# A change to a kernel

A Trainium2 kernel in Tile. Each change is traced through the code before it is run; then its result is given, and at the end why.

## The inputs

From the reference program:

~~~python
D_MODEL = 1024
BATCH = 1
SEQ = 512
DEPTH = 2
PLE_DIM = 256
N_MIXERS = 4
GROUP_W = 256
MIX_W = N_MIXERS * GROUP_W
EPS = 1e-6
CONV_K = 4
RET_HEADS = 4
RET_HD = GROUP_W // RET_HEADS
RET_CHUNK = 128
ROPE_BASE = 10000.0
LRU_BLOCKS = 4
LRU_BW = GROUP_W // LRU_BLOCKS
LRU_C = 8.0
S5_GW = 16
S5_GROUPS = GROUP_W // S5_GW
S5_STATE = 64
GDN_HEADS = 4
GDN_HD = GROUP_W // GDN_HEADS
GDN_CHUNK = 64
PEER_HEADS = 8
PEER_NKEYS = 128
PEER_N = PEER_NKEYS * PEER_NKEYS
PEER_DKEY = 128
PEER_HALF = PEER_DKEY // 2
PEER_TOPK = 16
PEER_BLOCK = 128
IN_SIZES = (GROUP_W, GROUP_W, GROUP_W, GROUP_W,
            GROUP_W, GROUP_W,
            GROUP_W,
            3 * GROUP_W, GDN_HEADS, GDN_HEADS, GROUP_W)
IN_W = sum(IN_SIZES)
IN_SPLITS = [int(c) for c in np.cumsum(IN_SIZES)[:-1]]
kernel_name = 'hybrid_retention_rglru_s5_gdn_peer'
~~~

The reference program's inputs, by name, type and shape:

~~~text
x: float32 [1, 512, 1024]
p: float32 [2, 1, 512, 256]
positions: int32 [1, 512]
mix_norm: float32 [2, 1024]
w_in: float32 [2, 1024, 2824]
ret_gn: float32 [2, 256]
lru_conv_w: float32 [2, 4, 256]
lru_conv_b: float32 [2, 256]
lru_w_a: float32 [2, 4, 64, 64]
lru_b_a: float32 [2, 256]
lru_w_x: float32 [2, 4, 64, 64]
lru_b_x: float32 [2, 256]
lru_lambda: float32 [2, 256]
s5_a_re: float32 [2, 16, 64]
s5_a_im: float32 [2, 16, 64]
s5_b_re: float32 [2, 16, 64, 16]
s5_b_im: float32 [2, 16, 64, 16]
s5_c_re: float32 [2, 16, 16, 64]
s5_c_im: float32 [2, 16, 16, 64]
s5_d: float32 [2, 256]
s5_log_dt: float32 [2, 16]
s5_glu_w: float32 [2, 256, 512]
s5_glu_b: float32 [2, 512]
gdn_conv_w: float32 [2, 4, 768]
gdn_a_log: float32 [2, 4]
gdn_dt_bias: float32 [2, 4]
gdn_norm: float32 [2, 64]
branch_norm: float32 [2, 4, 256]
w_out: float32 [2, 1024, 1024]
ffn_norm: float32 [2, 1024]
peer_wq: float32 [2, 1024, 1024]
peer_subkeys: float32 [2, 8, 2, 128, 64]
peer_u: float32 [2, 16384, 1024]
peer_v: float32 [2, 16384, 1024]
ple_norm: float32 [2, 1024]
ple_wg: float32 [2, 1024, 1024]
ple_wp: float32 [2, 256, 1024]
final_norm: float32 [1024]
~~~

## The kernel

This version passes the check below. Parts that the changes do not touch are left out, as marked.

~~~python
import math
from contextlib import ExitStack
import numpy as np
import concourse.bass as bass
import concourse.tile as tile
from concourse import mybir
from concourse._compat import with_exitstack
F32 = mybir.dt.float32
F32R = mybir.dt.float32r
I32 = mybir.dt.int32
U32 = mybir.dt.uint32
BF16 = mybir.dt.bfloat16
F16 = mybir.dt.float16
AF = mybir.ActivationFunctionType
ALU = mybir.AluOpType
AX = mybir.AxisListType
PSUM = bass.MemoryType.PSUM
DRAM = bass.MemoryType.DRAM
P = 128
T = 512
NTB = 4
D = 1024
KD = 8
L = 2
EPS = 1e-6
TWO_PI = 2.0 * math.pi
# ... lines 27 to 29 left out
    def __init__(self):
        self.off = {}
        self.parts = []
        self.n = 0
    def add(self, name, a):
        a = np.asarray(a, dtype=np.float32)
        assert a.shape[0] == P, (name, a.shape)
        self.off[name] = (self.n, a.shape[1:])
        flat = a.reshape(P, -1)
        self.parts.append(flat)
        self.n += flat.shape[1]
    def pack(self):
        return np.ascontiguousarray(np.concatenate(self.parts, axis=1))
def view(tl, fields, name):
    o, shp = fields[name]
    n = int(np.prod(shp)) if shp else 1
    ap = tl[:, o : o + n]
    if len(shp) == 2:
        ap = ap.rearrange("p (a b) -> p a b", a=shp[0])
    elif len(shp) == 3:
        ap = ap.rearrange("p (a b c) -> p a b c", a=shp[0], b=shp[1])
    elif len(shp) == 4:
        ap = ap.rearrange("p (a b c d) -> p a b c d", a=shp[0], b=shp[1], c=shp[2])
    return ap
# ... lines 54 to 64 left out
    lv = []
# ... lines 66 to 78 left out
LAMBDA_CD = [float((1.0 - 2.0 ** (-5.0 - h)) ** 128) for h in range(4)]
def col(v, n):
    return np.asarray(v).reshape(n, P).T
def rep(v):
    v = np.asarray(v).reshape(-1)
    return np.broadcast_to(v, (P, v.size))
def gain_vec(inp):
    f = Fields()
    for l in range(L):
        for k, n in (("mixg", "mix_norm"), ("ffng", "ffn_norm"), ("pleg", "ple_norm"), ("bng", "branch_norm")):
            f.add(k + str(l), col(np.asarray(inp[n])[l], 8))
    return f
# ... lines 91 to 111 left out
    def l2(a):
        a = np.broadcast_to(a[:, None, :], (16, 16, 64)) if a.ndim == 2 else a.transpose(0, 2, 1)
        return a.reshape(2, 8, 16, 64).transpose(1, 2, 0, 3).reshape(P, 128)
# ... lines 115 to 123 left out
def host_arrays(inp):
    A = {}
# ... lines 126 to 157 left out
    A = {k: np.ascontiguousarray(v) for k, v in A.items()}
    lay = {"a": ca.off, "b": cb.off, "g": gf.off, "l": lf[0].off, "s": sf[0].off}
    return A, lay
def drain(*gens):
    live = [[g, w] for g, w in gens]
    while live:
        for e in list(live):
            for _ in range(e[1]):
                try:
                    next(e[0])
                except StopIteration:
                    live.remove(e)
                    break
def banks(pp, tag, bufs):
    return lambda: pp.tile([P, T], F32, name="ps_" + tag, tag=tag, bufs=bufs)
class Z:
    def at(self, kd):
        return self.hi[:, kd, :], self.lo[:, kd, :]
class Mixed:
    def __init__(self, pool):
        self.pool, self.s, self.f = pool, {}, {}
    def tile(self, kc, part, dt):
        n = "zm%d%d" % (kc, part)
        return self.pool.tile([P, 2, T], dt, name=n, tag=n)
    def spare(self, kc, part):
        if (kc, part) not in self.s:
            self.s[kc, part] = self.tile(kc, part, F32)
        return self.s[kc, part]
    def at(self, kd):
        kc = kd // 2 * 2
        if kc not in self.f:
            self.f[kc] = [self.tile(kc, i, F32R) for i in range(2)]
        return [t[:, kd - kc, :] for t in self.f[kc]]
def ncols(f):
    return sum(int(np.prod(s)) for _, s in f.values())
class Ker:
    def __init__(self, ctx, tc, ap, lay):
# ... lines 195 to 197 left out
        self.V, self.A, self.G, self.PE = nc.vector, nc.scalar, nc.gpsimd, nc.tensor
        self.main = ctx.enter_context(tc.tile_pool(name="main", bufs=1))
        m = self.main
        self.ca = m.tile([P, ncols(lay["a"])], F32, name="ca")
        self.gv = m.tile([P, ncols(lay["g"])], F32, name="gv")
        self.pos = m.tile([P, NTB], I32, name="pos")
# ... lines 204 to 206 left out
    def load_consts(self):
        nc = self.nc
        nc.sync.dma_start(self.ca, self.ap["consts_a"])
        nc.sync.dma_start(self.gv, self.ap["gains"])
        nc.sync.dma_start(self.pos, self.ap["posT"])
        self.ident = self.c("ident")
    def c(self, n):
        if n in self.lay["a"]:
            return view(self.ca, self.lay["a"], n)
        return view(self.cb, self.lay["b"], n)
    def gain(self, n, l):
        return view(self.gv, self.lay["g"], n + str(l))
    def pool(self, c, n, side=None, **k):
        self.uid += 1
        k.setdefault("bufs", 1)
        if k.get("space") != DRAM:
            k["reuse_waits"] = "tile"
            if side:
                k["side"] = side
        return c.enter_context(self.tc.tile_pool(name="%s%d" % (n, self.uid), **k))
    def open_h(self, src, side):
        self.hctx = ExitStack()
        p = self.pool(self.hctx, "hp", side)
        self.h = p.tile([P, NTB, D], F32, name="h")
        for cs in (slice(0, 512), slice(512, 1024)):
            for tb in range(NTB):
                self.nc.sync.dma_start(self.h[:, tb, cs], src[tb * P : (tb + 1) * P, cs])
    def close_h(self):
        self.hctx.close()
        self.h = None
    def open_z(self, side):
# ... lines 238 to 240 left out
        z.hi = p.tile([P, KD, T], F32R, name="zhi")
        z.lo = p.tile([P, KD, T], F32R, name="zlo")
        z.rb = p.tile([P, T], F32, name="zrb")
        z.ss = p.tile([P, NTB, 4], F32, name="zss")
        z.s1 = p.tile([P, NTB], F32, name="zs1")
        z.rs = p.tile([P, NTB], F32, name="zrs")
        z.rsh = p.tile([P, NTB], F32, name="zrsh")
        z.pool, z.ctx = p, c
        return z
    def load_mix(self, pool, l):
        self.cb = pool.tile([P, ncols(self.lay["b"])], F32, name="cb")
        self.vec = pool.tile([P, ncols(self.lay["l"])], F32, name="vec")
        self.nc.sync.dma_start(self.vec, self.ap["lvec"][l])
        self.nc.sync.dma_start(self.cb, self.ap["consts_b"])
    def vv(self, n):
        return view(self.vec, self.lay["l"], n)
    def rsqrt(self, pool, out, x, n, tag):
        V = self.V
        y = out
        t = pool.tile([P, n], F32, name="rsq_t", tag=tag + "t")
        V.tensor_scalar(y.bitcast(I32), x.bitcast(I32), -0.5, 1597463007.0, op0=ALU.mult, op1=ALU.add)
        for _ in range(3):
            V.tensor_tensor(t, y, y, op=ALU.mult)
            V.scalar_tensor_tensor(t, t, -0.5, x, op0=ALU.mult, op1=ALU.mult)
            V.scalar_tensor_tensor(y, t, 1.5, y, op0=ALU.add, op1=ALU.mult)
    def reduce(self, x, g):
        self.V.tensor_reduce(g, x, axis=AX.X, op=ALU.add)
    def tt(self, out, a, b, op, eng=None):
        (eng or self.V).tensor_tensor(out, a, b, op=op)
    def mul(self, out, a, b, eng=None):
        (eng or self.V).tensor_tensor(out, a, b, op=ALU.mult)
    def add(self, out, a, b, eng=None):
        (eng or self.V).tensor_tensor(out, a, b, op=ALU.add)
    def sub(self, out, a, b, eng=None):
        (eng or self.V).tensor_tensor(out, a, b, op=ALU.subtract)
    def stt(self, out, a, s, b, op0, op1):
        self.V.scalar_tensor_tensor(out, a, s, b, op0=op0, op1=op1)
    def act(self, out, x, f, **k):
        self.A.activation(out, x, f, **k)
    def mm(self, out, l, r, start=True, stop=True):
        self.PE.matmul(out, l, r, start=start, stop=stop)
    def split(self, hi, lo, x, lo_eng=None):
        self.A.copy(hi, x)
        (lo_eng or self.V).tensor_tensor(lo, x, hi.bitcast(F32), op=ALU.subtract)
    def group3(self, out, lh, ll, rh, rl, first, last):
        self.mm(out, lh, rh, first, False)
        self.mm(out, lh, rl, False, False)
        self.mm(out, ll, rh, False, last)
    def z_cols(self, z, gain, i, bank, pool, squares=True):
        for kd in (2 * i, 2 * i + 1):
            ps = bank()
            for tb in range(NTB):
                self.PE.transpose(ps[:, tb * P : (tb + 1) * P], self.h[:, tb, kd * P : (kd + 1) * P], self.ident)
            self.act(z.hi[:, kd, :], ps, AF.Copy, scale=gain[:, kd : kd + 1])
            self.stt(z.lo[:, kd, :], ps, gain[:, kd : kd + 1], z.hi[:, kd, :].bitcast(F32), ALU.mult, ALU.subtract)
        if squares:
            for tb in range(NTB):
                sq = pool.tile([P, 256], F32, name="zsq", tag="zsq", bufs=1)
                self.act(sq, self.h[:, tb, 256 * i : 256 * i + 256], AF.Square, accum_out=z.ss[:, tb, i : i + 1])
    def z_all(self, z, gain, bank, pool):
        for i in range(4):
            self.z_cols(z, gain, i, bank, pool, False)
        for tb in range(NTB):
            sq = pool.tile([P, D], F32, name="zsqa", tag="zsqa")
            self.act(sq, self.h[:, tb, :], AF.Square, accum_out=z.s1[:, tb : tb + 1])
        self.z_scale(z, bank, pool, False)
    def z_scale(self, z, bank, pool, parts=True):
        V = self.V
# ... lines 309 to 313 left out
        ps = bank()
        for tb in range(NTB):
            b = pool.tile([P, P], F32, name="zbc", tag="zbc", bufs=2)
            V.tensor_copy(b, z.rs[:, tb : tb + 1].to_broadcast([P, P]))
            self.mm(ps[:, tb * P : (tb + 1) * P], b, self.ident)
        self.act(z.rb, ps, AF.Copy)
    WR = 2
    def proj(self, z, wap, blocks, pool, bank, wmax=256, lo_eng=None, per=2):
        nc = self.nc
        raws, sp = {}, {}
        NB = len(blocks)
        def load(x):
            i, hf = divmod(x, 2)
            if i >= NB:
                return
            c0, n = blocks[i][:2]
            r = pool.tile([P, 4, wmax], F32, name="wraw", tag="wraw", bufs=self.WR)
            nc.sync.dma_start(r[:, :, :n], wap[512 * hf : 512 * hf + 512, c0 : c0 + n].rearrange("(k p) c -> p k c", p=P))
            raws[x] = r
        def spl(x):
            if x // 2 >= NB:
                return
            n = blocks[x // 2][1]
            hi = pool.tile([P, 4, wmax], F32R, name="whi", tag="whi", bufs=3)
            lo = pool.tile([P, 4, wmax], F32R, name="wlo", tag="wlo", bufs=3)
            self.split(hi[:, :, :n], lo[:, :, :n], raws.pop(x)[:, :, :n], lo_eng)
            sp[x] = (hi, lo)
            load(x + self.WR)
# ... lines 342 to 347 left out
        for i, (c0, n, kind, cons) in enumerate(blocks):
            nj = n // P if kind == "C" else NTB
            for j in range(nj):
                ps = bank()
                for kd in range(KD):
# ... lines 353 to 356 left out
                    if kind == "C":
                        cs = slice(j * P, (j + 1) * P)
                        self.group3(ps, hi[:, cs], lo[:, cs], zh, zl, f, e)
                    else:
                        zs = slice(j * P, (j + 1) * P)
                        self.group3(ps[:, :n], zh[:, zs], zl[:, zs], hi[:, :n], lo[:, :n], f, e)
                    if kd == 3 and j == nj - 1:
                        spl(2 * i + 3)
                    if e:
                        cons(j, ps)
                        if j == 0:
                            spl(2 * i + 2)
                    if (kd + 1) % (per if kind == "C" else 2 * per) == 0:
                        yield
    def softplus(self, pool, out, x, n, tag):
        V = self.V
        e = pool.tile([P, n], F32, name="sp_e", tag=tag + "e")
        z = pool.tile([P, n], F32, name="sp_z", tag=tag + "z")
        z2 = pool.tile([P, n], F32, name="sp_z2", tag=tag + "z2")
        q = pool.tile([P, n], F32, name="sp_q", tag=tag + "q")
        self.stt(e, x, -1.0, x, ALU.mult, ALU.max)
        self.act(e, e, AF.Exp, scale=-1.0)
        V.tensor_scalar(z, e, 2.0, None, op0=ALU.add)
        V.reciprocal(z, z)
# ... lines 381 to 388 left out
    def conv(self, out, ps, w, b=None):
        if b is None:
            self.V.tensor_scalar(out, ps, w[:, 3:4], None, op0=ALU.mult)
        else:
            self.V.tensor_scalar(out, ps, w[:, 3:4], b, op0=ALU.mult, op1=ALU.add)
        for s in (1, 2, 3):
            self.stt(out[:, s:], ps[:, : T - s], w[:, 3 - s : 4 - s], out[:, s:], ALU.mult, ALU.add)
    def d_alloc(self, pool, cpool):
        self.dc = cpool.tile([P, 6, T], F32, name="dc")
        self.dba = pool.tile([P, NTB, 8], F32, name="dba")
        self.sdg = pool.tile([P, NTB, 256], F32, name="sdg")
    def scaled(self, ps):
        x = self.cvpool.tile([P, T], F32, name="cvx", tag="cvx", bufs=1)
        self.mul(x, ps, self.z.rb)
        return x
    def d_cons_qkv(self, b0):
        def f(j, ps):
            b = b0 + j
            y = self.dc[:, b, :]
            self.conv(y, self.scaled(ps), self.vv("gdn_cw")[:, b, :])
            self.act(y, y, AF.Silu)
        return f
    def d_cons_g(self, tb, ps):
        rs = self.z.rs[:, tb : tb + 1]
        self.V.tensor_scalar(self.dba[:, tb, :], ps[:, 0:8], rs, None, op0=ALU.mult)
        self.act(self.sdg[:, tb, :], ps[:, 8:264], AF.Silu, scale=rs)
    def gen_D(self, pool, sp, bank):
        c = self.c
        V, G, A = self.V, self.G, self.A
        H = 4
        t16 = lambda n: pool.tile([P, NTB, H], F32, name=n)
        f16 = lambda t: t.rearrange("p a b -> p (a b)")
        bc = lambda t, n: t.unsqueeze(2).to_broadcast([P, t.shape[1], n])
        r4 = lambda t: t.rearrange("p (a b) -> p a b", a=4)
        fl = lambda t: t.rearrange("p a b -> p (a b)")
        beta, la, eg, es = t16("dbeta"), t16("dla"), t16("deg"), t16("des")
        xx = t16("dxx")
        ea = pool.tile([P, H], F32, name="dea")
        self.act(beta, self.dba[:, :, 0:4], AF.Tanh, scale=0.5)
        V.tensor_scalar(beta, beta, 0.5, 0.5, op0=ALU.mult, op1=ALU.add)
        self.act(ea, self.vv("gdn_alog"), AF.Exp)
        self.add(xx, self.dba[:, :, 4:8], self.vv("gdn_dtb").unsqueeze(1).to_broadcast([P, NTB, H]))
        self.softplus(pool, f16(la), f16(xx), 16, "dsp")
        self.stt(la, la, -1.0, ea.unsqueeze(1).to_broadcast([P, NTB, H]), ALU.mult, ALU.mult)
        yield
        ps = bank()
        self.mm(ps[:, 0:16], c("tri"), f16(la))
        self.mm(ps[:, 16:32], c("mEE")[:, 0], f16(la))
        for i in range(8):
            lab = pool.tile([P, 2, 64], F32, name="dlab", tag="dlab", bufs=2)
            G.tensor_copy(lab, f16(la)[:, 2 * i : 2 * i + 2].unsqueeze(2).to_broadcast([P, 2, 64]))
            self.mm(ps[:, 32 + 2 * i : 34 + 2 * i], fl(lab), c("blkind"))
        cdb = pool.tile([P, NTB, 2, 2], F32, name="dcdb")
        self.act(f16(eg), ps[:, 0:16], AF.Exp)
        self.act(f16(es), ps[:, 16:32], AF.Exp)
        self.act(cdb.rearrange("p a b c -> p (a b c)"), ps[:, 32:48], AF.Exp)
        yield
        S = pool.tile([P, 2, P], F32, name="dS")
# ... lines 447 to 449 left out
        ss, rs = pool.tile([P, NTB, 8], F32, name="dss"), pool.tile([P, NTB, 8], F32, name="drs")
        sc = pool.tile([P, 6, NTB, H], F32, name="dsc")
        qks, vbs = [], []
        for tb in range(NTB):
            ts = slice(tb * P, (tb + 1) * P)
            qk = sp.tile([P, 8, 64], F32, name="dqk", tag="dqk", bufs=4)
            vb = pool.tile([P, 256], F32, name="dvb", tag="dvb", bufs=4)
            ps = bank()
            for b in range(4):
                self.PE.transpose(ps[:, b * P : (b + 1) * P], self.dc[:, b, ts], self.ident)
            self.act(fl(qk), ps, AF.Copy)
            sq = sp.tile([P, 8, 64], F32, name="dsq", tag="dnk", bufs=2)
            G.tensor_tensor(sq, qk, qk, op=ALU.mult)
# ... lines 463 to 465 left out
            for b in range(2):
                self.PE.transpose(ps2[:, b * P : (b + 1) * P], self.dc[:, 4 + b, ts], self.ident)
            self.mul(r4(vb), r4(ps2[:, 0:256]), bc(beta[:, tb, :], 64))
            qks.append(qk)
# ... lines 470 to 481 left out
        def prep(tb):
            qk, vb = qks[tb], vbs[tb]
            t4 = lambda n, s: pool.tile([P] + s, F32, name=n, tag=n, bufs=4)
            kT = t4("dkT", [4, 2, P])
            kbg, kde = t4("dkbg", [256]), t4("dkde", [256])
            for hf in range(2):
                nk = sp.tile([P, 2, 256], F32, name="dnk", tag="dnk", bufs=2)
# ... lines 489 to 492 left out
                for i in range(2):
                    for b in range(2):
                        self.PE.transpose(ps[:, (2 * i + b) * P : (2 * i + b + 1) * P], nk[:, i, b * P : (b + 1) * P], self.ident)
                self.act(kT[:, 2 * hf : 2 * hf + 2].rearrange("p a b c -> p (a b c)"), ps, AF.Copy)
                yield
            self.mul(r4(kbg), qk[:, 4:8, :], bc(sc[:, 2, tb], 64), G)
# ... lines 499 to 501 left out
        def inverse(tb, hp):
            kT, kbg, kde, vb = tk[tb]
            fl2 = lambda t: t.rearrange("p a b c -> p (a b c)")
            la2 = la[:, tb, 2 * hp : 2 * hp + 2].unsqueeze(2).to_broadcast([P, 2, P])
            m2 = lambda a: a.unsqueeze(1).to_broadcast([P, 2, P])
            m4 = lambda n: c(n).unsqueeze(2).to_broadcast([P, 2, 2, P])
            quad = lambda n, b=4: pool.tile([P, 2, 2, P], F32, name=n, tag=n, bufs=b)
            pr = [slice(0, 64), slice(64, 128)]
            lam = quad("dX")
            self.mul(lam[:, 0], m2(c("mEE")[:, 0]), la2, G)
            self.mul(lam[:, 1], m2(c("tri")), la2, G)
            E = quad("dE")
            aT = pool.tile([P, 2, P], F32, name="daT", tag="daT", bufs=8)
            ps = bank()
            self.mm(ps[:, 0:256], c("tri"), fl(lam[:, 0]))
            self.mm(ps[:, 256:512], c("mEE")[:, 0], fl(lam[:, 1]))
            self.act(fl2(E), ps, AF.Exp)
            yield
            self.mul(aT, E[:, 1], m2(c("tri")), G)
            self.mul(E, E, m4("mEE"), G)
            for h in range(2):
                ps = bank()
                kn, kb, qn = kT[pr[h], 0, hp], kT[pr[h], 1, hp], kT[pr[h], 2, hp]
                self.mm(ps[:, 0:128], kb, kn)
                self.mm(ps[:, 128:256], kn, kb)
                self.mm(ps[:, 256:384], kn, qn)
                self.mul(E[:, :, h], ps[:, 0:256].rearrange("p (a b) -> p a b", a=2), E[:, :, h])
                self.mul(aT[:, h], ps[:, 256:384], aT[:, h])
            yield
            X = quad("dX")
            self.mul(X, E, m4("nlv"))
            self.add(X, X, self.ident.unsqueeze(1).unsqueeze(1).to_broadcast([P, 2, 2, P]), G)
            Tm, Mm, Lm = X[:, 0], X[:, 1], E[:, 0]
            yield
            for lv in range(5):
                ps = bank()
                for h in range(2):
                    self.mm(ps[:, h * P : (h + 1) * P], Lm[:, h, :], Mm[:, h, :])
                AT = pool.tile([P, 2, P], F32, name="dAT", tag="dAT", bufs=4)
                self.mul(AT, ps[:, 0:256].rearrange("p (a b) -> p a b", a=2), m2(c("lvT")[:, lv]))
                yield
                ps = bank()
                for h in range(2):
                    if lv < 4:
                        self.mm(ps[:, h * P : (h + 1) * P], AT[:, h, :], Tm[:, h, :])
                    self.mm(ps[:, 256 + h * P : 256 + (h + 1) * P], Tm[:, h, :], AT[:, h, :])
                if lv < 4:
                    self.sub(fl2(X), fl2(X), ps)
                else:
                    self.sub(fl(Mm), fl(Mm), ps[:, 256:512])
                yield
            U = pool.tile([P, P], F32, name="dU", tag="dU", bufs=6)
            wT = pool.tile([P, P], F32, name="dwT", tag="dwT", bufs=6)
            ps = bank()
            for h in range(2):
                hs = slice(128 * hp + 64 * h, 128 * hp + 64 * h + 64)
                self.mm(ps[:, 64 * h : 64 * h + 64], Mm[:, h, :], vb[:, hs])
                self.mm(ps[pr[h], 128:256], kbg[:, hs], Mm[:, h, :])
            self.act(U, ps[:, 0:128], AF.Copy)
            self.act(wT, ps[:, 128:256], AF.Copy)
            res[tb, hp] = (U, wT, aT)
            yield
        def state(tb, hp):
            kT, kbg, kde, vb = tk[tb]
            U, wT, aT = res[tb, hp]
            pr = [slice(0, 64), slice(64, 128)]
            hc = slice(128 * hp, 128 * hp + 128)
            vn = pool.tile([P, P], F32, name="dvn", tag="dvn", bufs=2)
            G.memset(vn[64:128, :], 0.0)
            for c2 in range(2):
                rw = pr[c2]
                ps = bank()
                self.mm(ps[rw, 0:128], wT[:, rw], S[:, hp, :])
                self.sub(vn[rw, :], U[rw, :], ps[rw, 0:128])
                yield
                ps = bank()
# ... lines 578 to 580 left out
                for h in range(2):
                    self.mm(ps2[rw, pr[h]], aT[:, h, rw], vn[:, pr[h]], False, h == 1)
                for h in range(2):
                    self.stt(S[pr[h], hp, pr[h]], S[pr[h], hp, pr[h]], cdb[pr[h], tb, hp, c2 : c2 + 1], ps[pr[h], pr[h]], ALU.mult, ALU.add)
                self.act(self.oD[rw, tb, hc], ps2[rw, 0:128], AF.Copy)
                yield
        def both(*gs):
            live = list(gs)
            while live:
                for g in list(live):
                    try:
                        next(g)
                    except StopIteration:
                        live.remove(g)
                        continue
                    yield
        def st(tb):
            yield from both(state(tb, 0), state(tb, 1))
        def seq(*gs):
            for g in gs:
                yield from g
# ... lines 602 to 604 left out
        def tail(t0, n):
# ... lines 606 to 608 left out
            sq = fl(pool.tile([P, 2, P], F32, name="dsqo", tag="dAT", bufs=4)).unsqueeze(1)
            sm = lambda k, w: pool.tile([P, w], F32, name=k, tag=k + str(n), bufs=2)
# ... lines 611 to 615 left out
            yield
            self.mul(o16, o16, r16.unsqueeze(2).to_broadcast([P, m, 64]))
            self.mul(o, o, sg)
            for t in range(n):
# ... lines 620 to 623 left out
            for t in range(n):
                self.act(o[:, t], o[:, t], AF.Copy, scale=r1[:, t : t + 1])
            yield
            for j in range(2):
                ps = bank()
                for t in range(n):
                    self.PE.transpose(ps[:, t * P : (t + 1) * P], o[:, t, j * P : (j + 1) * P], self.ident)
                g = self.gain("bng", self.l)[:, 6 + j : 7 + j]
                cs = slice(t0 * P, (t0 + n) * P)
                zh, zl = self.zm.at(6 + j)
                self.act(zh[:, cs], ps[:, : n * P], AF.Copy, scale=g)
                self.stt(zl[:, cs], ps[:, : n * P], g, zh[:, cs].bitcast(F32), ALU.mult, ALU.subtract)
                yield
        sg = self.sdg.rearrange("p t (h e) -> p (t h) e", e=64)
        self.mul(sg, sg, self.vv("gdn_norm").unsqueeze(1).to_broadcast([P, 16, 64]), G)
        yield from both(inverse(2, 0), inverse(2, 1), inverse(3, 0), inverse(3, 1), seq(st(0), st(1)))
        yield from both(st(2), tail(0, 1))
        yield from both(st(3), seq(tail(1, 1), tail(2, 1)))
        yield from tail(3, 1)
    def sincos(self, pool, sn, cs, ang, n, tag):
        V = self.V
        k = pool.tile([P, n], F32, name="scK", tag=tag)
        V.tensor_scalar(k, ang, 1.0 / TWO_PI, 12582912.0, op0=ALU.mult, op1=ALU.add)
        V.tensor_scalar(k, k, 12582912.0, None, op0=ALU.subtract)
        self.stt(cs, k, -CW1, ang, ALU.mult, ALU.add)
        self.stt(cs, k, -CW2, cs, ALU.mult, ALU.add)
        V.tensor_scalar(cs, cs, 3.1415925, -3.1415925, op0=ALU.min, op1=ALU.max)
        self.act(sn, cs, AF.Sin)
        self.stt(cs, cs, -1.0, cs, ALU.mult, ALU.min)
        V.tensor_scalar(cs, cs, 0.5 * math.pi, None, op0=ALU.add)
        self.act(cs, cs, AF.Sin)
    def rope_tables(self, dst, pool):
        self.rsin = dst.tile([P, NTB, 32], F32, name="rsin")
        self.rcos = dst.tile([P, NTB, 32], F32, name="rcos")
        fl = lambda t: t.rearrange("p a b -> p (a b)")
        pf = pool.tile([P, NTB], F32, name="posf")
        ang = pool.tile([P, NTB, 32], F32, name="ropea")
        self.V.tensor_copy(pf, self.pos)
        for tb in range(NTB):
            self.V.tensor_scalar(ang[:, tb, :], self.c("invf"), pf[:, tb : tb + 1], None, op0=ALU.mult)
        self.sincos(pool, fl(self.rsin), fl(self.rcos), fl(ang), 128, "ropek")
    def a_alloc(self, pool):
        self.aq = pool.tile([P, NTB, 256], F32, name="aq")
        self.ak = pool.tile([P, NTB, 256], F32, name="ak")
        self.av = pool.tile([P, NTB, 256], F32, name="av")
        self.ag = pool.tile([P, NTB, 256], F32, name="ag")
    def a_cons(self, what):
        def f(tb, ps):
# ... lines 672 to 675 left out
            dst = {"q": self.aq, "k": self.ak, "v": self.av}[what][:, tb, :]
            self.act(dst, ps[:, :256], AF.Copy, scale=rs)
            if what == "v":
                return
            V, G = self.V, self.G
            x = dst.rearrange("p (a b c) -> p a b c", a=4, b=2)
            t1, t2 = x[:, :, 0, :], x[:, :, 1, :]
            cs = self.rcos[:, tb].unsqueeze(1).to_broadcast([P, 4, 32])
            sn = self.rsin[:, tb].unsqueeze(1).to_broadcast([P, 4, 32])
            m = [self.cvpool.tile([P, 4, 32], F32, name="am%d" % i, tag="am%d" % i, bufs=1) for i in range(4)]
            self.mul(m[0], t1, cs)
            self.mul(m[1], t2, sn, G)
            self.mul(m[2], t1, sn)
            self.mul(m[3], t2, cs, G)
            self.sub(t1, m[0], m[1])
            self.add(t2, m[2], m[3], G)
        return f
    def gen_A(self, pool, bank, out):
        V, G, c = self.V, self.G, self.c
        r4 = lambda t: t.rearrange("p (a b) -> p a b", a=4)
        fl = lambda t: t.rearrange("p a b -> p (a b)")
        pr = [slice(0, 64), slice(64, 128)]
        S = pool.tile([P, 2, P], F32, name="aS")
        V.memset(S, 0.0)
        for tb in range(NTB):
            kd = pool.tile([P, 256], F32, name="akd", tag="akd", bufs=2)
            self.mul(r4(kd), r4(self.ak[:, tb]), c("kdec").unsqueeze(2).to_broadcast([P, 4, 64]), G)
            ps = bank()
            for b in range(4):
                self.PE.transpose(ps[:, b * P : (b + 1) * P], (self.aq, self.ak)[b // 2][:, tb, (b % 2) * P : (b % 2 + 1) * P], self.ident)
            qkT = self.zm.spare(0, 0)[:, tb % 2, :].rearrange("p (a b) -> p a b", a=4)
            self.act(fl(qkT), ps, AF.Copy)
            yield
            sT = self.zm.spare(0, 1)[:, tb % 2, :].rearrange("p (a b) -> p a b", a=4)
# ... lines 710 to 720 left out
            for h in range(4):
                self.mm(po[:, 64 * h : 64 * h + 64], sT[:, h, :], self.av[:, tb, 64 * h : 64 * h + 64])
            self.mul(r4(out[:, tb]), r4(ps[:, 0:256]), c("qdec").unsqueeze(2).to_broadcast([P, 4, 64]))
            self.add(out[:, tb], out[:, tb], po[:, 0:256])
            if tb < NTB - 1:
# ... lines 726 to 730 left out
        mu = pool.tile([P, 16], F32, name="amu")
        va = pool.tile([P, 16], F32, name="ava")
        rs = pool.tile([P, 16], F32, name="ars")
        sq = self.zm.spare(0, 1).rearrange("p a (b c) -> p (a b) c", c=64)
        b16 = lambda t: t.unsqueeze(2).to_broadcast([P, 16, 64])
        self.reduce(o16, mu)
        V.tensor_scalar(mu, mu, 1.0 / 64, None, op0=ALU.mult)
        self.sub(o16, o16, b16(mu))
        self.act(sq, o16, AF.Square)
        self.reduce(sq, va)
        V.tensor_scalar(va, va, 1.0 / 64, EPS, op0=ALU.mult, op1=ALU.add)
        self.rsqrt(pool, rs, va, 16, "a16")
        self.mul(o16, o16, b16(rs))
        self.mul(self.ag, self.ag, self.vv("retgn").unsqueeze(1).to_broadcast([P, NTB, 256]), G)
        yield
        self.mul(out, out, self.ag, G)
        yield
    def b_alloc(self, pool):
        self.xb = pool.tile([P, 2, T], F32, name="xb")
        self.lg = pool.tile([P, 2, T], F32, name="lg")
    def b_cons_x(self, j, ps):
        self.conv(self.xb[:, j, :], self.scaled(ps), self.vv("lru_cw")[:, j, :], self.vv("lru_cb")[:, j : j + 1])
    def b_cons_g(self, j, ps):
        self.mul(self.lg[:, j, :], ps, self.z.rb)
    def gen_B(self, l, pool, bank, y):
        V, G = self.V, self.G
        w = pool.tile([P, 2, 2, P], F32, name="lruw")
        self.nc.sync.dma_start(w, self.ap["lru_w"][l])
        t2 = lambda n: pool.tile([P, 2], F32, name=n)
# ... lines 760 to 768 left out
        one = lambda n: pool.tile([P, T], F32, name=n, tag=n)
        for j in range(2):
# ... lines 771 to 777 left out
            self.act(it, ps, AF.Tanh, scale=0.5, bias=bx[:, j : j + 1])
            self.act(a[:, j], rt, AF.Exp, scale=nc8[:, j : j + 1], bias=nc8[:, j : j + 1])
            self.act(th[:, j], rt, AF.Tanh, scale=c8[:, j : j + 1], bias=c8[:, j : j + 1])
            yield
# ... lines 782 to 794 left out
    def finish_B(self, pool, bank, y):
        V = self.V
        sq = self.zm.spare(2, 1)
        self.act(sq, y, AF.Square)
        ones = pool.tile([P, P], F32, name="bones")
        V.memset(ones, 1.0)
        ps = bank()
# ... lines 802 to 804 left out
        ss = pool.tile([P, NTB], F32, name="bss")
        rs = pool.tile([P, NTB], F32, name="brs")
# ... lines 807 to 809 left out
        ps = bank()
        for tb in range(NTB):
            rb = pool.tile([P, P], F32, name="brb", tag="brb", bufs=2)
            V.tensor_scalar(rb, ones, rs[:, tb : tb + 1], None, op0=ALU.mult)
            self.mm(ps[:, tb * P : (tb + 1) * P], rb, self.ident)
        yield
        for j in range(2):
# ... lines 817 to 822 left out
    def finish_T(self, pool, bank, o, kc, tag):
        V = self.V
        ss = pool.tile([P, NTB], F32, name="fss" + tag)
        rs = pool.tile([P, NTB], F32, name="frs" + tag)
        sq = pool.tile([P, 256], F32, name="fsq", tag="fsq")
# ... lines 828 to 843 left out
    def c_alloc(self, pool):
        self.su = pool.tile([P, 2, T], F32, name="su")
    def c_cons(self, j, ps):
        self.mul(self.su[:, j, :], ps, self.z.rb)
    TOFF = [int(v) for v in np.cumsum([0, 2048, 2560, 1024, 2048, 8])]
    def c_views(self, p):
        self.W2 = p[0].rearrange("p (k b r g n) -> p k b r g n", k=4, b=2, r=2, g=2)
        self.CA = p[1].rearrange("p (r q j c) -> p r q j c", r=2, q=8, j=5)
        self.Kb = p[2].rearrange("p (b j c) -> p b j c", b=2, j=4)
        self.E4 = p[3].rearrange("p (r q m) -> p r q m", r=2, q=8)
        self.r4 = p[4]
    def c_load(self, pool, Td):
        p = []
        for i in range(5):
            t = pool.tile([P, self.TOFF[i + 1] - self.TOFF[i]], F32, name="s5t%d" % i, tag="s5t%d" % i)
            self.nc.sync.dma_start(t, Td[:, self.TOFF[i] : self.TOFF[i + 1]])
            p.append(t)
        self.c_views(p)
    def cmul(self, orr, oi, ar, ai, br, bi, t1, t2, eng=None, conj=False):
        self.mul(t1, ar, br)
        self.mul(t2, ai, bi)
        (self.add if conj else self.sub)(orr, t1, t2)
        self.mul(t1, ar, bi, eng)
        self.mul(t2, ai, br, eng)
        (self.sub if conj else self.add)(oi, t1, t2, eng)
    def gen_Cprep(self, l, pool, bank, Td):
        V, G, nc = self.V, self.G, self.nc
        nv = ncols(self.lay["s"])
        raw = pool.tile([P, max(nv, 1024)], F32, name="s5raw", tag="s5raw")
        nc.sync.dma_start(raw, self.ap["s5vec"][l])
        fv = lambda n: view(raw, self.lay["s"], n)
        par = pool.tile([P, 2], F32, name="s5par")
        o = self.lay["b"]["par"][0]
        nc.sync.dma_start(par, self.ap["consts_b"][:, o : o + 2])
        vec = pool.tile([P, 2], F32, name="s5dv")
        o = self.lay["l"]["s5d"][0]
        nc.sync.dma_start(vec, self.ap["lvec"][l][:, o : o + 2])
        N = 136
        t = lambda n, s=[N]: pool.tile([P] + s, F32, name=n)
        p = [pool.tile([P, self.TOFF[i + 1] - self.TOFF[i]], F32, name="s5p%d" % i, tag="s5p%d" % i) for i in range(2)]
# ... lines 884 to 960 left out
        p.append(pool.tile([P, max(nv, 1024)], F32, name="s5p2", tag="s5raw")[:, 0:1024])
# ... lines 962 to 983 left out
        p.append(pool.tile([P, 2048], F32, name="s5p3", tag="s5p0"))
# ... lines 985 to 1000 left out
    def gen_C(self, l, pool, bank, out):
        V, G, nc = self.V, self.G, self.nc
        gw = pool.tile([P, 2, 512], F32, name="gluw")
        nc.sync.dma_start(gw, self.ap["glu_w"][l].rearrange("(k p) c -> p k c", p=P))
        D0 = pool.tile([P, 8, P], F32, name="sD0", tag="sD0")
# ... lines 1006 to 1008 left out
        X = [sp8(4, 0), sp8(4, 1)]
        s1, s2 = (pool.tile([P, 2, T], F32, name=n) for n in ("sx1", "sx2"))
        v8 = lambda t: t.rearrange("p a (b c) -> p (a b) c", b=4)
        xms = v8(s1).rearrange("p (a b) c -> p a b c", a=2)
        fl = lambda t: t.rearrange("p a b -> p (a b)")
# ... lines 1014 to 1030 left out
        Z = pool.tile([P, 2, 8, P], F32, name="sZ", tag="s5t0")
# ... lines 1032 to 1060 left out
        zbs = pool.tile([P, 2, T], F32, name="szb", tag="sD0")
# ... lines 1062 to 1072 left out
    PS, PG = 2000, 2000
    GS = 32768.0
    NA = 52
    CLEN = [16, 8, 5, 4, 3, 2, 2, 2] + [1] * 8
    def u_mm(self, z, bank, hi, lo, out, per=KD):
        ps = bank()
        for kd in range(KD):
            self.group3(ps, hi[:, kd, :], lo[:, kd, :], z.hi[:, kd, :], z.lo[:, kd, :], kd == 0, kd == KD - 1)
            if (kd + 1) % per == 0 and kd < KD - 1:
                yield
        self.mul(out, ps, z.rb)
        self.act(out, out, AF.Gelu_apprx_tanh)
    def gen_ahead(self, l, z, pool, bank, Ad):
        nc = self.nc
        raws, sp = {}, {}
        def load(a):
            if a < self.NA:
                raws[a] = pool.tile([P, KD, P], F32, name="uraw", tag="uraw", bufs=2)
                nc.sync.dma_start(raws[a], self.ap["uT"][l, a])
        def spl(a):
            if a < self.NA:
                hi = pool.tile([P, KD, P], F32R, name="uhi", tag="uhi", bufs=2)
                lo = pool.tile([P, KD, P], F32R, name="ulo", tag="ulo", bufs=2)
                self.split(hi, lo, raws.pop(a), self.G)
                sp[a] = (hi, lo)
# ... lines 1098 to 1101 left out
        for a in range(self.NA):
            load(a + 2)
            spl(a + 1)
            o = pool.tile([P, T], F32, name="aout", tag="aout", bufs=2)
# ... lines 1106 to 1108 left out
    def top16(self, pool, val, idx, src, n):
        V = self.V
        tmp = pool.tile([P, P], F32, name="tk_tmp", tag="tk_tmp", bufs=2)
        V.max(val(0), src)
        V.max_index(idx(0), val(0), src)
        V.match_replace(tmp[:, :n], val(0), src, -3.0e38)
        V.max(val(1), tmp[:, :n])
        V.max_index(idx(1), val(1), tmp[:, :n])
    def topk_tables(self, pool):
        G = self.G
        starts = np.cumsum([0] + self.CLEN)
        self.t_start = pool.tile([P, 16, P], BF16, name="t_start")
        self.t_len = pool.tile([P, 16, P], BF16, name="t_len")
        self.t_row = pool.tile([P, 16, P], BF16, name="t_row")
        for a in range(16):
            G.memset(self.t_start[:, a], float(starts[a]))
            G.memset(self.t_len[:, a], float(self.CLEN[a - 1]) if a else 0.0)
            G.memset(self.t_row[:, a], float(a))
        self.t_iota = pool.tile([P, P, 8], BF16, name="t_iota")
        self.V.tensor_copy(self.t_iota, self.c("iota").unsqueeze(2).to_broadcast([P, P, 8]))
    def gen_select(self, pool, rpool, bank_s, qT, subT, tb, res):
        V, G = self.V, self.G
        H = 8
        starts = np.cumsum([0] + self.CLEN)
        ts = slice(tb * P, (tb + 1) * P)
        t2 = lambda n, s, d=F32, b=1: pool.tile([P] + s, d, name=n, tag=n, bufs=b)
        fl = lambda t: t.rearrange("p a b -> p (a b)")
# ... lines 1136 to 1183 left out
        def tree(x, out, eng):
            n = 16
            while n > 2:
                n //= 2
                eng.tensor_tensor(x[:, 0:n], x[:, 0 : 2 * n : 2], x[:, 1 : 2 * n : 2], op=ALU.add)
            eng.tensor_tensor(out, x[:, 0], x[:, 1], op=ALU.add)
        M = t2("tM", [16, P], BF16)
        W = t2("tW", [16, P], BF16)
# ... lines 1192 to 1205 left out
        ps = bank_s()
        for i in range(3):
            self.PE.transpose(ps[:, i * P : (i + 1) * P], fl(sel[:, i]), self.ident)
        ii = rpool.tile([P, 2, P], BF16, name="tii", tag="tii", bufs=2)
        gh, gl = (rpool.tile([P, P], F16, name=n, tag=n, bufs=2) for n in ("tgh", "tgl"))
# ... lines 1211 to 1215 left out
    def gen_gates(self, pool, bank_g, tb, res, Gd):
        V, G, nc = self.V, self.G, self.nc
        NB = 8
        ii, gh, gl = res[tb]
        def onehots(t0):
            t3 = lambda n: pool.tile([P, P, NB], F16, name=n, tag=n, bufs=2)
            o1, o2, oh, ol = t3("to1"), t3("to2"), t3("toh"), t3("tol")
            over = lambda x: x[:, t0 : t0 + NB].unsqueeze(1).to_broadcast([P, P, NB])
            self.tt(o1, self.t_iota, over(ii[:, 0]), ALU.is_equal)
            self.mul(oh, o1, over(gh), G)
            self.tt(o2, self.t_iota, over(ii[:, 1]), ALU.is_equal)
            self.mul(ol, o1, over(gl))
            return o2, oh, ol
        nxt = onehots(0)
        yield
        for t0 in range(0, P, NB):
# ... lines 1232 to 1234 left out
            if t0 % 32 == 0:
                stg = pool.tile([P, P, 32], F32, name="tstg", tag="tstg", bufs=2)
# ... lines 1237 to 1247 left out
    def peer(self, l, z, sides, prep=None):
        nc = self.nc
        so, sn = sides
        with ExitStack() as c0:
            dr = self.pool(c0, "pdr", space=DRAM)
            Gd = dr.tile([P, 16, P, 32], F32, name="Gd")
            Ad = dr.tile([self.NA, P, T], F32, name="Ad")
            cq = c0.enter_context(ExitStack())
            wp = self.pool(cq, "fw", sn)
            def cons(b0):
                def f(j, ps):
                    self.mul(qT[:, b0 + j, :], ps, z.rb)
                return f
            pj = self.proj(z, self.ap["wq"][l], [(256 * i, 256, "C", cons(2 * i)) for i in range(4)], wp, lambda: qbank())
            self.take(pj, 2)
            with ExitStack() as c1:
                qp = self.pool(c1, "qp", so)
                qT = qp.tile([P, 8, T], F32, name="qT")
                subT = qp.tile([P, 8, P], F32, name="subT")
# ... lines 1267 to 1272 left out
                with ExitStack() as c2:
# ... lines 1274 to 1281 left out
                    S = lambda tb: self.gen_select(ks, kp, bs, qT, subT, tb, res)
# ... lines 1283 to 1324 left out
    def gen_dense(self, l, z, rpool, mpool, bank_u, bank_v, Gd, Ad):
        V, G, nc = self.V, self.G, self.nc
        NC = P
        gts, Ws, acts, us, vs = {}, {}, {}, {}, {}
        def load_u(a):
            if a >= NC:
                return
            if a < self.NA:
                t = rpool.tile([P, T], F32, name="dact", tag="dact", bufs=4)
                nc.sync.dma_start(t, Ad[a])
                acts[a] = t
            else:
                r = pool.tile([P, KD, P], F32, name="uraw", tag="uraw", bufs=3)
                nc.sync.dma_start(r, self.ap["uT"][l, a])
                us[a] = r
        def load_v(a):
            if a >= NC:
                return
            r = rpool.tile([P, D], F32, name="vraw", tag="vraw", bufs=3)
            nc.sync.dma_start(r, self.ap["v"][l, a])
            vs[a] = r
        def load_g(a):
            if a >= NC or a % 4:
                return
            t = rpool.tile([P, 16, 4, 32], F32, name="dg", tag="dg", bufs=2)
            nc.sync.dma_start(t.rearrange("p b a t -> p b (a t)"), Gd[:, :, a : a + 4, :].rearrange("p b a t -> p b (a t)"))
            gts[a // 4] = t
        def split_u(a):
            if a >= NC or a < self.NA:
                return
            r = us.pop(a)
            hi = pool.tile([P, KD, P], F32R, name="uhi", tag="uhi", bufs=2)
            lo = pool.tile([P, KD, P], F32R, name="ulo", tag="ulo", bufs=2)
            self.split(hi, lo, r, G)
            us[a] = (hi, lo)
        def split_v(a):
            if a >= NC:
                return
            r = vs.pop(a)
            hi = pool.tile([P, D], F32R, name="vhi", tag="vhi", bufs=4)
            lo = pool.tile([P, D], F32R, name="vlo", tag="vlo", bufs=4)
            self.split(hi, lo, r)
            vs[a] = (hi, lo)
        def up(a):
            if a >= NC:
                return
            if a >= self.NA:
                t = rpool.tile([P, T], F32, name="dact", tag="dact", bufs=4)
# ... lines 1373 to 1378 left out
            hi = pool.tile([P, T], F32R, name="whi", tag="whi", bufs=4)
            lo = pool.tile([P, T], F32R, name="wlo", tag="wlo", bufs=4)
            self.split(hi, lo, t)
            Ws[a] = (hi, lo)
        def down(a0, dh):
            ds = slice(dh * 512, dh * 512 + 512)
            for tb in range(NTB):
                ps = bank_v()
                ts = slice(tb * P, (tb + 1) * P)
                for a in (a0, a0 + 1):
                    (wh, wl), (vh, vl) = Ws[a], vs[a]
                    self.group3(ps, wh[:, ts], wl[:, ts], vh[:, ds], vl[:, ds], a == a0, a == a0 + 1)
                self.add(self.h[:, tb, ds], self.h[:, tb, ds], ps)
# ... lines 1392 to 1421 left out
    PD, PC, BD = 0, 0, 4
    R0, R1, RC, RA = 2, 1.3, 0.4, 0.4
    def mixer(self, l, z, Td, gain, opened, sides, prep=None):
# ... lines 1425 to 1427 left out
        with ExitStack() as c0:
# ... lines 1429 to 1439 left out
            with ExitStack() as c1:
# ... lines 1441 to 1460 left out
                D = self.gen_D(dp, dcp, bd)
                def d1():
                    while not self.d_prepared:
                        self.take(D, 1)
                        yield
# ... lines 1466 to 1470 left out
            self.oD = self.pool(c0, "od", sa).tile([P, NTB, 256], F32, name="oD")
# ... lines 1472 to 1476 left out
                def c_():
                    yield from self.gen_C(l, cp, bj, oC)
                    yield from self.finish_T(cp, bj, oC, 4, "C")
                def a_():
                    yield from self.gen_A(cp, bj, oA)
                    yield from self.finish_T(cp, bj, oA, 0, "A")
                def b_():
                    yield from self.gen_B(l, cp, bj, yB)
                    yield from self.finish_B(cp, bj, yB)
# ... lines 1486 to 1500 left out
    def take(g, n):
        for _ in range(n):
            next(g, None)
    def residual(self, z, wap, pool):
        def cons(i):
            def f(tb, ps):
                hs = self.h[:, tb, 256 * i : 256 * i + 256]
                self.add(hs, hs, ps[:, 0:256])
            return f
        return self.proj(z, wap, [(256 * i, 256, "T", cons(i)) for i in range(4)], pool, lambda: self.rbank(), per=4)
    def blockwise(self, pj, znew, gain, bank, pool, first=2):
        self.take(pj, first)
        for i in range(4):
            self.take(pj, 1)
            if i and znew is not None:
                self.z_cols(znew, gain, i - 1, bank, pool)
            self.take(pj, 3)
        self.take(pj, 1)
        if znew is not None:
            self.z_cols(znew, gain, 3, bank, pool)
            self.z_scale(znew, bank, pool)
    def ple(self, l, z, znew, gain, out):
        nc = self.nc
        with ExitStack() as c:
# ... lines 1525 to 1528 left out
            praw = sp.tile([P, 2, T], F32, name="praw")
            nc.sync.dma_start(praw, self.ap["pT"][l].rearrange("(k p) t -> p k t", p=P))
            wraw = sp.tile([P, 2, D], F32, name="wpraw")
            nc.sync.dma_start(wraw, self.ap["ple_wp"][l].rearrange("(k p) c -> p k c", p=P))
            ph, pl = sp.tile([P, 2, T], F32R, name="ph"), sp.tile([P, 2, T], F32R, name="pl")
            wh, wl = sp.tile([P, 2, D], F32R, name="wph"), sp.tile([P, 2, D], F32R, name="wpl")
            bq, bt = banks(pp, "q", 2), banks(pp, "t", 2)
            if znew is None:
                self.fn = sp.tile([P, D], F32, name="fnorm")
                nc.sync.dma_start(self.fn, self.ap["fnorm"])
                self.fs = sp.tile([P, NTB, 4], F32, name="fns")
            def cons(i):
                def f(tb, ps):
                    tg = sp.tile([P, 256], F32, name="tg", tag="tg", bufs=3)
                    self.act(tg, ps[:, 0:256], AF.Tanh, scale=z.rsh[:, tb : tb + 1])
                    p2 = bq()
                    cs, ts = slice(256 * i, 256 * i + 256), slice(tb * P, (tb + 1) * P)
                    for k in range(2):
                        self.group3(p2[:, 0:256], ph[:, k, ts], pl[:, k, ts], wh[:, k, cs], wl[:, k, cs], k == 0, k == 1)
                    hs = self.h[:, tb, cs]
                    self.stt(tg, tg, 1.0, p2[:, 0:256], ALU.add, ALU.mult)
                    self.stt(hs, tg, 0.5, hs, ALU.mult, ALU.add)
                    if znew is None:
                        self.final(sp, i, tb, out)
# ... lines 1553 to 1559 left out
    def blockwise2(self, pj, *a):
        def g():
            yield
            yield from pj
        self.blockwise(g(), *a)
    def final(self, pool, i, tb, out):
        V = self.V
        sq = pool.tile([P, 256], F32, name="fsq", tag="fsq", bufs=2)
# ... lines 1568 to 1570 left out
        s1 = pool.tile([P, 1], F32, name="fs1", tag="fs1", bufs=2)
        rs = pool.tile([P, 1], F32, name="frs", tag="frs", bufs=2)
# ... lines 1573 to 1575 left out
        for cs in (slice(0, 512), slice(512, 1024)):
            o = pool.tile([P, 512], F32, name="oo", tag="oo", bufs=4)
            self.stt(o, self.h[:, tb, cs], rs, self.fn[:, cs], ALU.mult, ALU.mult)
            self.nc.sync.dma_start(out[tb * P : (tb + 1) * P, cs], o)
    def run(self, out):
        nc = self.nc
        self.dr = self.pool(self.ctx, "dr", space=DRAM)
        Td = [self.dr.tile([P, self.TOFF[5]], F32, name="Td%d" % l) for l in range(L)]
# ... lines 1584 to 1593 left out
        for l in range(L):
            a, b = l % 2, 1 - l % 2
            def opened():
                zs[b] = self.open_z(side[b])
                self.open_h(hsrc, side[b])
                return zs[b]
# ... lines 1600 to 1604 left out
            if not last:
                hsrc = self.dr.tile([T, D], F32, name="Hd%d" % l)
# ... lines 1607 to 1614 left out
def tile_trunk(ctx, tc, out, ap, lay):
    with ExitStack() as c:
        Ker(c, tc, ap, lay).run(out)
def kernel(**inputs):
# ... lines 1619 to 1623 left out
    for name, a in A.items():
        arrays[f"in_{name}_dram"] = a
        ap[name] = nc.dram_tensor(f"in_{name}_dram", a.shape, mybir.dt.from_np(a.dtype), kind="ExternalInput").ap()
    out = nc.dram_tensor("out_0_dram", (1, T, D), F32, kind="ExternalOutput").ap()
# ... lines 1628 to 1632 left out
~~~

## The check

Each version is built for the chip and then run in the instruction-level simulator with its race detector on. The run must end, and the outputs must be finite and agree with the reference within bounds. A version can fail by a data race, a semaphore race, a deadlock, NaN or inf, wrong values, a read of memory that it has not written, or a refusal by the build. The simulator fills memory that was never written with NaN and refuses most reads of bytes that still belong to an earlier tile. Tile gives a tile its slot at its first write; tiles of one tag take their slots in the order in which the code first writes them, while other ready work may be reordered; a deadlock over slots is found when the kernel is built.

## Change 1, to the kernel above

~~~diff
--- before.py
+++ after.py
@@ -504,52 +504,54 @@
             fl2 = lambda t: t.rearrange("p a b c -> p (a b c)")
             la2 = la[:, tb, 2 * hp : 2 * hp + 2].unsqueeze(2).to_broadcast([P, 2, P])
             m2 = lambda a: a.unsqueeze(1).to_broadcast([P, 2, P])
-            m4 = lambda n: c(n).unsqueeze(2).to_broadcast([P, 2, 2, P])
             quad = lambda n, b=4: pool.tile([P, 2, 2, P], F32, name=n, tag=n, bufs=b)
             pr = [slice(0, 64), slice(64, 128)]
-            lam = quad("dX")
-            self.mul(lam[:, 0], m2(c("mEE")[:, 0]), la2, G)
-            self.mul(lam[:, 1], m2(c("tri")), la2, G)
+            h2 = lambda t: t.rearrange("p (a b) -> p a b", a=2)
+            low = c("mEE")[:, 0]
+            lam = quad("dX")[:, 0]
+            self.mul(lam, m2(low), la2, G)
             E = quad("dE")
             aT = pool.tile([P, 2, P], F32, name="daT", tag="daT", bufs=8)
             ps = bank()
-            self.mm(ps[:, 0:256], c("tri"), fl(lam[:, 0]))
-            self.mm(ps[:, 256:512], c("mEE")[:, 0], fl(lam[:, 1]))
-            self.act(fl2(E), ps, AF.Exp)
-            yield
-            self.mul(aT, E[:, 1], m2(c("tri")), G)
-            self.mul(E, E, m4("mEE"), G)
+            self.mm(ps[:, 0:256], c("tri"), fl(lam))
+            self.act(fl(E[:, 1]), ps[:, 0:256], AF.Exp)
+            yield
+            self.mul(E[:, 0], E[:, 1], m2(low), G)
+            ps = bank()
             for h in range(2):
-                ps = bank()
                 kn, kb, qn = kT[pr[h], 0, hp], kT[pr[h], 1, hp], kT[pr[h], 2, hp]
-                self.mm(ps[:, 0:128], kb, kn)
-                self.mm(ps[:, 128:256], kn, kb)
-                self.mm(ps[:, 256:384], kn, qn)
-                self.mul(E[:, :, h], ps[:, 0:256].rearrange("p (a b) -> p a b", a=2), E[:, :, h])
-                self.mul(aT[:, h], ps[:, 256:384], aT[:, h])
+                self.mm(ps[:, h * P : (h + 1) * P], kb, kn)
+                self.mm(ps[:, 256 + h * P : 256 + (h + 1) * P], qn, kn)
+            self.mul(fl2(E), ps, fl2(E))
             yield
             X = quad("dX")
-            self.mul(X, E, m4("nlv"))
+            Tm, Mm, Lm = X[:, 0], X[:, 1], E[:, 0]
+            self.mul(Tm, Lm, m2(c("nlv")[:, 0]), G)
+            ps = bank()
+            for i in range(2):
+                for h in range(2):
+                    self.PE.transpose(ps[:, (2 * i + h) * P : (2 * i + h + 1) * P], E[:, i, h, :], self.ident)
+            self.mul(Mm, h2(ps[:, 0:256]), m2(c("nlv")[:, 1]))
+            self.mul(aT, h2(ps[:, 256:512]), m2(c("tri")))
             self.add(X, X, self.ident.unsqueeze(1).unsqueeze(1).to_broadcast([P, 2, 2, P]), G)
-            Tm, Mm, Lm = X[:, 0], X[:, 1], E[:, 0]
             yield
             for lv in range(5):
                 ps = bank()
                 for h in range(2):
                     self.mm(ps[:, h * P : (h + 1) * P], Lm[:, h, :], Mm[:, h, :])
                 AT = pool.tile([P, 2, P], F32, name="dAT", tag="dAT", bufs=4)
-                self.mul(AT, ps[:, 0:256].rearrange("p (a b) -> p a b", a=2), m2(c("lvT")[:, lv]))
+                self.mul(AT, h2(ps[:, 0:256]), m2(c("lvT")[:, lv]))
                 yield
                 ps = bank()
                 for h in range(2):
-                    if lv < 4:
-                        self.mm(ps[:, h * P : (h + 1) * P], AT[:, h, :], Tm[:, h, :])
-                    self.mm(ps[:, 256 + h * P : 256 + (h + 1) * P], Tm[:, h, :], AT[:, h, :])
+                    self.mm(ps[:, h * P : (h + 1) * P], Tm[:, h, :], AT[:, h, :])
+                self.sub(fl(Mm), fl(Mm), ps[:, 0:256])
+                yield
                 if lv < 4:
-                    self.sub(fl2(X), fl2(X), ps)
-                else:
-                    self.sub(fl(Mm), fl(Mm), ps[:, 256:512])
-                yield
+                    ps = bank()
+                    for h in range(2):
+                        self.PE.transpose(ps[:, h * P : (h + 1) * P], Mm[:, h, :], self.ident)
+                    self.act(fl(Tm), ps[:, 0:256], AF.Copy)
             U = pool.tile([P, P], F32, name="dU", tag="dU", bufs=6)
             wT = pool.tile([P, P], F32, name="dwT", tag="dwT", bufs=6)
             ps = bank()
~~~

### Trace

1. The diff is one hunk inside `inverse(tb, hp)`; its parts in order:
- `m4` removed; `h2` and `low = c("mEE")[:, 0]` added.
- `lam` shrinks to half `[:, 0]` of a `dX` tile; one GpSimd multiply instead of two.
- One matmul into `ps[:, 0:256]`; Exp writes `E[:, 1]` only.
- `E[:, 0] = E[:, 1] * low` on GpSimd; the early `aT` write is removed.
- `ps = bank()` moves out of the `h` loop: four matmuls share one PSUM tile, columns 0:128, 256:384, 128:256, 384:512; one VectorE multiply over all of `E`.
- `Tm` written on GpSimd; four new PE transposes of `E` into a new bank; `Mm` and `aT` written from it on VectorE.
- In the `lv` loop: `Mm` update moves to columns 0:256; `Tm` is rebuilt by two transposes and a ScalarE copy for `lv < 4`.

2. `lam` and the first bank. `self.mul(lam, m2(low), la2, G)` writes `[P, 2, P]` in SBUF, legal for GpSimd. `fl(lam)` reads exactly that half, 256 columns. The other half of that `dX` tile is neither written nor read. Exp reads `ps[:, 0:256]`, the columns the matmul wrote. `E[:, 0]` is first written by the multiply from `E[:, 1]`, so `fl2(E)` is complete before the VectorE multiply reads it. No unwritten read here.

3. Can the new exponent overflow? The lines that build `tri` and `mEE` are left out. The matmul and Exp on `tri` and `lam[:, 0]` are the same operation that filled old `E[:, 0]`. From the printed code, `la` is minus softplus times `exp(alog)`, so it is not positive; if the masks are 0/1, as their use as multipliers suggests, the exponent is at most 0. The values are finite, since the passing version computed the identical numbers and multiplied them onward.

4. The shared bank, run by hand. `pr = [slice(0, 64), slice(64, 128)]`.
- h = 0: `kn, kb, qn` are `kT[0:64, ...]`. `self.mm(ps[:, 0:128], kb, kn)` and `self.mm(ps[:, 256:384], qn, kn)`. Operands start at partition 0, K = 64, output on 128 partitions.
- h = 1: operands are `kT[64:128, ...]`. `self.mm(ps[:, 128:256], kb, kn)` and `self.mm(ps[:, 384:512], qn, kn)`. Operands start at partition 64, output again on all 128 partitions.
The tile is `[P, T]` fp32, 512 × 4 = 2048 bytes per partition: one bank. All four writes cover all four quadrants of it.

5. Do written-bits spoil the values? Each matmul has `start=True, stop=True`, clears bits only, and overwrites its own columns. Nothing accumulates, so data from earlier matmuls stays readable. That suspicion closes on the defaults of `mm`.

6. Do the h = 0 and h = 1 matmuls collide? The Trainium skill, "TensorE: Matmul & The Clock Gate", states that the row position of a matmul follows the start partition of its operands, and that matmuls in distinct row groups run concurrently, starting a few nanoseconds apart. So h = 0 is row tile 0 and h = 1 is row tile 64. The Trainium skill, "PSUM — Partial Sum Buffer", states that different row tiles may not access one bank at the same time, that software has to synchronise them, and that two such writes of one tiling mode into one bank and quadrant raise the collision error whatever the columns.

7. What orders them? The second matmul of h = 0 (columns 256:384) is directly followed on TensorE by the first of h = 1 (columns 128:256). No `yield`, no other engine's access to `ps` and no data dependence lies between them: both only read `kT`, and their columns are disjoint. Tile gives two TensorE instructions on one bank queue order only, and that is not enough across row tiles. In-order start and finish does not stop the two from overlapping. In the old code `ps = bank()` stood inside `for h in range(2)`, so each row tile had its own live tile and its own bank, and a reused slot waited for the VectorE reads of the earlier tile. Hoisting that line removed this separation. Finding: a PSUM bank conflict between two unordered TensorE writes, first met in the first `inverse` call, and repeated in each `(tb, hp)`.

8. Values, in case the conflict went unflagged. With `mm(out, l, r) = l.T @ r`: column layout `(i, h)` matches `fl2(E)`: 0:256 is `E[:, 0, h]`, 256:512 is `E[:, 1, h]`. `E[:, 0, h] = (kb.T kn) * decay * low` equals old `Lm`. `E[:, 1, h][i, j] = (q_i · k_j) * decay[i, j]`; its transpose times `tri` gives `aT[j, i]`, against old `(kn.T qn) * E_old[:, 1] * tri`. The two agree if old `E[:, 1]` is the transpose of old `E[:, 0]`: the old exponent was `low.T @ (tri * la)`, element `[j, i] = Σ_p low[p, j] tri[p, i] la[p]`, and the new is `[i, j] = Σ_p tri[p, i] low[p, j] la[p]`. They are equal. `Mm` needs old `E[:, 1]` masked by `mEE[:, 1]` to be the transpose of `Lm`; that rests on the constant lines left out.

9. The four transposes. Inputs `E[:, i, h, :]` are `[128, 128]` SBUF on all 128 partitions, one row tile, fp32 out into columns 0, 128, 256, 384. `Mm` and `aT` each take one PSUM input and one SBUF input on VectorE, which is legal. `Tm` (GpSimd) and `Mm` (VectorE) are both written before `self.add(X, X, ...)` reads all of `X`.

10. The `lv` loop. Trip 0: `AT = (Lm.T Mm) * lvT[0]`, then `Mm -= Tm.T AT`, then `Tm = Mm.T`. The old update `Tm -= AT.T Tm` is the transpose of `Tm.T AT`, so the invariant `Tm = Mm.T` gives the same result; it needs `nlv[:, 1]` to be the transpose of `nlv[:, 0]`, also left out. Trips 1 to 3 repeat this. Trip 4 skips the rebuild, and `Tm` is not read afterwards. The copy into `Tm` follows the matmul reads of `Tm` through Tile's tracking of `X`. All these matmuls have K = 128.

11. Slots. SBUF tags and `bufs` are unchanged. Every new bank is written and read with no `yield` in between. The first write of `aT` moves later, still once per call, 8 slots for 8 calls. `inverse` now has 3 + 10 + 1 = 14 yields, as before. The `bufs` of `bd` are left out; in `inverse` each tile's readers precede the next tile's first write in code order, so no slot cycle is visible.

12. Weighing. Steps 2, 3, 5 and 8 to 11 show no unwritten read, illegal operand or deadlock. The one fault shown by printed lines is the row-tile sharing of steps 6 and 7; the missing ordering is structural and present on every schedule. The forecast is a failure by PSUM bank conflict at `self.mm(ps[:, 128:256], kb, kn)` for h = 1.

Verdict before the run: it fails with a data race (chance of passing: 14 in 100).

### Result

The version failed with a data race.

~~~text
PsumBankConflict: PSUM bank conflict (core 0): PE WRITE(ps_d_1813) and the earlier PE WRITE(ps_d_1813) both use PSUM bank 6, partitions 0-31, and nothing orders them: the earlier instruction is PE instruction #868 and engine PE is only synchronized with PE instructions through #857. PSUM collision: two Tensor Engine matmuls from different row tiles (stationary operands at SBUF partitions 0 and 64, tiling mode 64x128) write the same PSUM bank quadrant (partitions 0-127 and 0-127) without ordering. The PE array runs different row tiles of one tiling mode concurrently; on trn2 this is NRT error 1004 (PSUM_COLLISION) at 4 or more fp32 columns per matmul and silently wrong sums at 1-2 columns.
Prior Instruction I-1815 :  PE Matmult out=[dt.float32@ps_d_1813_set+256:[[512, 128], [1, 128]]] in=[dt.float32@dkT_1674_set:[[1024, 64], [1, 128]], dt.float32@dkT_1674_set+512:[[1024, 64], [1, 128]]] start_tensor_calc=True stop_tensor_calc=True tile_size=(64, 128) tile_position=(0, 0) 
Current Instruction I-1816 :  PE Matmult out=[dt.float32@ps_d_1813_set+128:[[512, 128], [1, 128]]] in=[dt.float32@dkT_1674_set+65536:[[1024, 64], [1, 128]], dt.float32@dkT_1674_set+65792:[[1024, 64], [1, 128]]] start_tensor_calc=True stop_tensor_calc=True tile_size=(64, 128) tile_position=(64, 0) 
~~~

## Trying a fix

Step 7 found this fault. I-1815 is `qn, kn` for h = 0 (position 0, offset 256); I-1816 is `kb, kn` for h = 1 (position 64, offset 128). Both write `ps_d_1813`, bank 6, unordered. Each row tile needs its own live PSUM tile again; everything else can stay.

~~~diff
--- before.py
+++ after.py
@@ -518,10 +518,10 @@
             yield
             self.mul(E[:, 0], E[:, 1], m2(low), G)
-            ps = bank()
             for h in range(2):
+                ps = bank()
                 kn, kb, qn = kT[pr[h], 0, hp], kT[pr[h], 1, hp], kT[pr[h], 2, hp]
-                self.mm(ps[:, h * P : (h + 1) * P], kb, kn)
-                self.mm(ps[:, 256 + h * P : 256 + (h + 1) * P], qn, kn)
-            self.mul(fl2(E), ps, fl2(E))
+                self.mm(ps[:, 0:128], kb, kn)
+                self.mm(ps[:, 128:256], qn, kn)
+                self.mul(E[:, :, h], h2(ps[:, 0:256]), E[:, :, h])
             yield
             X = quad("dX")
~~~

Each tile now receives matmuls of one row tile only, and a reused slot waits for its VectorE reader. The two multiplies cover both halves of `E` for each head, so the transposes read complete data. The loop takes two tiles, as the passing kernel did, with each read before the next is written. The remaining risk is the values: the left-out masks `nlv` and `mEE` are likely transposed pairs, which the transposed `Mm` needs. Chance of passing: 88 in 100.

The patched version passed the check.

The run confirms that one PSUM tile per head clears the conflict, and that the values agree with the reference; the patched version was not run on a chip. The patch cures the fault: each row tile again has its own live tile. It gives up the shared bank and the single multiply over `E`, and keeps the rest of the change. The forecast's pairing of `nlv` and `mEE` was a guess at left-out lines. The printed lines of `inverse` show no other such place.

## Why change 1 failed

The rule comes from the Trainium skill, "PSUM — Partial Sum Buffer": different row tiles may not access one bank at the same time, and software must keep them apart. Before the change, a fresh `bank()` for each `h` did so, and a reused slot waited for the VectorE reads.

The fault is real on trn2: that page gives error 1004 from 4 fp32 columns per matmul, and these write 128 (chip not run).

The trace in hindsight. Steps 6 and 7 decided it. Step 6's "whatever the columns" is too wide if read as any width: the message gives the error at 4 or more fp32 columns per matmul and silently wrong sums at 1-2.

Steps 3, 8 and 10 rested on the left-out constants `tri`, `mEE` and `nlv`; step 11 on the left-out `bufs` of `bd`. The patched version keeps the single Exp, the four transposes and the `Tm` rebuild, so its pass settles the overflow, transpose and slot doubts in the simulator.

Step 5's claim that four `start=True` matmuls in one bank keep their values is not run at these lines, since the repair leaves two per tile. The passing kernel runs the same pattern in `z_scale`, where `self.mm(ps[:, tb * P : (tb + 1) * P], b, self.ident)` writes four column blocks of one tile. The trace named no second fault, and the patched run showed none.

To carry over. When a change packs several matmuls into one PSUM tile or hoists the tile's allocation out of a loop, list each matmul's operand start partition. Matmuls from different row tiles of one tiling mode, here partitions 0 and 64, that write the same bank and quadrant need separate live PSUM tiles, or a wait or an explicit drain between them, even when their columns are disjoint.
